# A change to a kernel

A Trainium2 kernel in raw Bass. Each change is traced through the code before it is run; then its result is given, and at the end why.

## The inputs

From the reference program:

~~~python
D_MODEL = 1024
BATCH = 1
SEQ = 256
DEPTH = 1
N_MIXERS = 3
CONF_CONV_WIDTH = 31
POOL_WINDOWS = (2, 4, 8, 16)
POOL_GROUPS = len(POOL_WINDOWS)
POOL_GROUP_DIM = D_MODEL // POOL_GROUPS
SHORT_CONV_WIDTH = 3
FFN_CONV_WIDTH = 3
D_FF = 2816
RMS_EPS = 1e-6
LN_EPS = 1e-5
N_A = (DEPTH + N_MIXERS - 1) // N_MIXERS
N_B = (DEPTH + N_MIXERS - 2) // N_MIXERS
N_C = (DEPTH + N_MIXERS - 3) // N_MIXERS
DEPTH_2 = 2
CHUNK = 64
N_MEM = 256
HEAD_DIM = 64
MIX_WIDTH = (D_MODEL * 3) // 4
N_MIX_HEADS = MIX_WIDTH // HEAD_DIM
MEM_WIDTH = D_MODEL - MIX_WIDTH
N_MEM_HEADS = MEM_WIDTH // HEAD_DIM
DECAY_LORA = 64
AAA_LORA = 64
GATE_LORA = 128
Q_BLOCK = 128
N_MIXERS_2 = 2
N_RWKV = (DEPTH_2 + 1) // 2
N_SB = DEPTH_2 // 2
ALPHA = (2 * DEPTH_2) ** 0.25
BETA = (8 * DEPTH_2) ** -0.25
LNX_EPS = 64e-5
RWKV_SHIFT = 3 * MIX_WIDTH + DECAY_LORA + AAA_LORA + GATE_LORA
RWKV_IN = RWKV_SHIFT + MEM_WIDTH
SB_IN = 3 * MIX_WIDTH + MEM_WIDTH
_drawn_inputs = setup_inputs
def setup_inputs(seed=0):
    out = dict(first_inputs(seed))
    for name, value in second_inputs(seed + 1).items():
        if name != "x":
            out[name + "_2"] = value
    return out
def setup_inputs(seed=0):
    import zlib
    import numpy as np
    out = dict(_drawn_inputs(seed))
    spreads = {}
    factors = {'norm_pre_mix': 3.3,
     'norm_post_mix': 3.123,
     'norm_post_ffn': 3.879,
     'a_pw1_b': 7.69,
     'a_dw_b': 4.049,
     'a_ln_g': 2.985,
     'a_ln_b': 8.0,
     'a_pw2_b': 5.195,
     'f_dw_b': 6.976,
     'rwkv_w_up_2': 8.0,
     'rwkv_k_k_2': 4.919,
     'rwkv_k_a_2': 2.982,
     'rwkv_lnx_g_2': 8.0,
     'rwkv_lnx_b_2': 8.0}
    for name, (base, spread) in spreads.items():
        noise = np.random.default_rng([zlib.crc32(name.encode()), seed]).standard_normal(out[name].shape)
        drawn = base * np.exp(spread * noise) if base else spread * noise
        out[name] = __import__('jax').numpy.asarray(drawn.astype(out[name].dtype))
    for name, factor in factors.items():
        out[name] = (out[name] * factor).astype(out[name].dtype)
    return out
~~~

## The kernel

This version passes the check below. Parts that the changes do not touch are left out, as marked.

~~~python
import math
from contextlib import ExitStack
import concourse.bass as bass
from concourse import mybir
F32 = mybir.dt.float32
F32R = mybir.dt.float32r
ALU = mybir.AluOpType
ACT = mybir.ActivationFunctionType
AX_X = mybir.AxisListType.X
P = 128
SEQ, D, DFF = 256, 1024, 2816
NT = SEQ // P
# ... lines 13 to 15 left out
SHIFTS = 4
# ... lines 17 to 31 left out
SHIFT_LEN = SEQ + TAPS - SHIFTS
# ... lines 33 to 36 left out
        self.sem, self.total, self.count, self.todo = sem, 0, {}, []
# ... lines 38 to 51 left out
        self.sem, self.n = sem, 0
# ... lines 53 to 56 left out
    def step(self, eng, ins):
        self.mark(ins)
        eng.wait_ge(self.sem, self.n)
class Ring:
# ... lines 61 to 75 left out
    def split_hi(self, act, g):
# ... lines 77 to 79 left out
        act.activation(self.parts[:, g % 2, 0], self.raw[:, g % 2], ACT.Copy).then_inc(self.hi_done, 1)
# ... lines 81 to 148 left out
def build_program(nc, A, out):
    with ExitStack() as ctx:
        def sb(name, shape, dt=F32):
            return ctx.enter_context(nc.sbuf_tensor(name, shape, dt))
        def sem(name):
            return ctx.enter_context(nc.semaphore(name))
# ... lines 155 to 202 left out
        dve_steps, act_steps, pool_steps = Steps(sem("dve_steps")), Steps(sem("act_steps")), Steps(sem("pool_steps"))
# ... lines 204 to 217 left out
            eng.dma_start(rows[:, slot], vec.partition_broadcast(P)).then_inc(rows_loaded, 16)
        def loads(sp, name, n_a, n_b=0):
            for g in range(sec[name] + 2, sec[name] + 2 + n_a):
                ring_a.load(sp, g)
        def rms_root(act, t, src, junk, total, root):
            act_steps.step(act, act.activation(junk, src, ACT.Square, accum_out=stats[:, t, total:total + 1]))
            act.activation(stats[:, t, root:root + 1], stats[:, t, total:total + 1], ACT.Sqrt, bias=eps[:, 0:1],
                           scale=1.0 / D).then_inc(root_done[t], 1)
        X_PARTS = [(0, 0, KD), (1, 0, KD // 2), (1, KD // 2, KD)]
        def turn_x_pe(pe):
            for part in X_PARTS:
                t, k0, k1 = part
                pe.wait_ge(dve_out.sem, dve_out.at(("x", part)))
                for k in range(k0, k1):
                    ins = pe.transpose(turned_tok[:, t, k], x_tok[:, t, k * P:(k + 1) * P], ident[:])
                ins.then_inc(turned_done.up(part), 1)
        def first_hi(act):
            act.wait_ge(turned_done.sem, turned_done.at(X_PARTS[0]))
            act.activation(actT[:, 0, :, 0:P], turned_tok[:, 0], ACT.Copy).then_inc(act_out.up("hi"), 1)
        def first_lo(dve):
            dve.wait_ge(act_out.sem, act_out.at("hi"))
            dve_steps.step(dve, dve.tensor_tensor(actT[:, 1, :, 0:P], turned_tok[:, 0],
                                                  actT[:, 0, :, 0:P].bitcast(F32), ALU.subtract))
        def take_x():
            turned_at = [turned_done.at(part) for part in X_PARTS[1:]]
            def on_act(act):
                for h in range(2):
                    act.wait_ge(turned_done.sem, turned_at[h])
                    act.activation(actT[:, 0, 4 * h:4 * h + 4, P:SEQ], turned_tok[:, 1, 4 * h:4 * h + 4],
                                   ACT.Copy).then_inc(input_hi.up(h), 1)
            def on_dve(dve):
                for h in range(2):
                    dve.wait_ge(input_hi.sem, input_hi.at(h))
                    dve.tensor_tensor(actT[:, 1, 4 * h:4 * h + 4, P:SEQ], turned_tok[:, 1, 4 * h:4 * h + 4],
                                      actT[:, 0, 4 * h:4 * h + 4, P:SEQ].bitcast(F32),
                                      ALU.subtract).then_inc(input_lo.up(h), 1)
            return on_act, on_dve
        def wait_input(pe, k):
            if k % 4 == 0:
                pe.wait_ge(input_lo.sem, input_lo.at(k // 4))
        def expect_input():
            input_hi.events([0, 1])
            input_lo.events([0, 1])
        def first_block():
            mods, u_pad, taps_w, shifted, conv, sq, sig, rstd, modp, yb, stat32, sel, mask32 = carve(
                (MOD_SLOTS, ACH), (2, PAD + SEQ + 2), (2, QUAD * TAPS), (2 * 4, SHIFT_LEN), (KD, SEQ), (KD, SEQ),
                (2, SEQ), (SEQ,), (2, MOD_COLS), (NT, D), (KD, QUAD), (P,), (QUAD,))
            hT = sq
            xn = conv.rearrange("p k t -> p (k t)").rearrange("p (t d) -> p t d", t=NT)
            junk = sq.rearrange("p k t -> p (k t)").rearrange("p (t d) -> p t d", t=NT)
            csilu, csig = small[:, 0:KD], small[:, KD:2 * KD]
            mem_raw = b_raw[:].rearrange("p a n -> p (a n)")
            mem_parts = b_parts[:].rearrange("p a b n -> p (a b n)").rearrange("p (s n) -> p s n", s=2)
            memT = [mem_parts[:, s].rearrange("p (k m) -> p k m", k=KD) for s in range(2)]
            taps = [taps_w[:, b].rearrange("p (k c) -> p k c", c=QUAD) for b in range(2)]
            quad = [slice(q * QUAD, (q + 1) * QUAD) for q in range(4)]
            g_pw1, g_mem, g_pw2 = sec["pw1"], sec["mem_kv"], sec["pw2"]
            g_next, b_next = sec["ffn"], sec["ffn", "B"]
            x_loaded, mem_loaded, row_loaded = sem("x_loaded"), sem("mem_loaded"), sem("row_loaded")
            gates_loaded = sem("gates_loaded")
            mod_loaded = [sem(f"mod_loaded{s}") for s in range(MOD_SLOTS)]
            mod_used, mod_taken, mod_posted, post_read = (sem(n) for n in ("mod_used", "mod_taken", "mod_posted",
                                                                         "post_read"))
            cond_ready, cond_sig = sem("cond_ready"), sem("cond_sig")
# ... lines 282 to 288 stand in the diff
                                                                            "std_done"))
            normal_done, silu_done, silu_lo = sem("normal_done"), sem("silu_done"), sem("silu_lo")
            first_half, x_done = sem("first_half"), sem("x_done")
            h_turned, h_hi, h_affine = ([sem(f"{n}{t}") for t in range(NT)] for n in ("h_turned", "h_hi", "h_affine"))
            def unit_chunks(u):
                return [2 * u, 2 * u + 1] if u < 8 else [8 + u]
            def mod_bank(i):
                return 2 + i % 2 if i < 8 else (6, 3)[i % 2] if i < 20 else 4 + i % 2
            def post_bank(u):
                return 1 if u < 4 else 7
            def load_mod(sp, i):
                if i >= MOD_SLOTS:
                    sp.wait_ge(mod_used, i - MOD_SLOTS + 1)
                sp.dma_start(mods[:, i % MOD_SLOTS], A["mod_w"][MOD_ORDER[i]]).then_inc(mod_loaded[i % MOD_SLOTS], 16)
            def mod_sum(pe, i):
                pe.wait_ge(mod_loaded[i % MOD_SLOTS], 16 * (i // MOD_SLOTS + 1))
                if i >= 2:
                    pe.wait_ge(mod_taken, i - 1)
                for k in range(KD):
                    ins = pe.matmul(ps[quad[k % 4], mod_bank(i), 0:MOD_COLS], stat32[:, k],
                                    mods[:, i % MOD_SLOTS, k * MOD_COLS:(k + 1) * MOD_COLS], start=k < 4, stop=k >= 4)
                ins.then_inc(mod_used, 1)
            def mod_take(act, i):
                act.wait_ge(mod_used, i + 1)
                if i >= 2:
                    act.wait_ge(mod_posted, (i - 2) // 2 + 1 if i < 18 else i - 9)
                act.activation(modp[:, i % 2], ps[:, mod_bank(i), 0:MOD_COLS], ACT.Copy).then_inc(mod_taken, 1)
            def mod_post(pe, u):
                pe.wait_ge(mod_taken, unit_chunks(u)[-1] + 1)
                if 0 < u < 12:
                    pe.wait_ge(post_read, u)
                for s, i in enumerate(unit_chunks(u)):
                    if u < 8:
                        for h in range(2):
                            ins = pe.matmul(ps[:, post_bank(u), MOD_COLS + 2 * s + h:MOD_COLS + 2 * s + h + 1],
                                            modp[:, i % 2, h * P:(h + 1) * P], sel[:, 0:1], start=True, stop=True)
                    else:
                        c = u - 12
                        out_ = ps[:, 7, MOD_COLS:512] if u < 12 else \
                            ps[:, 6 + c // 2, (c % 2) * MOD_COLS:(c % 2 + 1) * MOD_COLS]
                        ins = pe.matmul(out_, sel, modp[:, i % 2], start=True, stop=True)
                ins.then_inc(mod_posted, 1)
            def mod_columns(dve, u):
                sh, scl, norm = ("mod_sh_m", "mod_sc_m", "norm_pre_mix") if u < 4 else \
                    ("mod_sh_f", "mod_sc_f", "norm_pre_ffn")
                k, row = 2 * (u % 4), 2 * (u // 4)
                pair = slice(k, k + 2)
                posted = ps[:, post_bank(u), MOD_COLS:MOD_COLS + 4]
                dve.wait_ge(mod_posted, u + 1)
                dve_steps.mark(dve.tensor_tensor(mod_cols[:, row, pair], posted[:, 0:2], cols(sh, KD)[:, pair], ALU.add))
                dve_steps.step(dve, dve.tensor_tensor(mod_cols[:, row + 1, pair], posted[:, 2:4], cols(scl, KD)[:, pair],
                                                      ALU.add))
                dve.scalar_tensor_tensor(mod_cols[:, row + 1, pair], mod_cols[:, row + 1, pair], 1.0,
                                         cols(norm, KD)[:, pair], ALU.add, ALU.mult).then_inc(post_read, 1)
            def mod_gate(dve, u):
                c = slice((u - 8) * MOD_COLS, (u - 7) * MOD_COLS)
                dve.wait_ge(mod_posted, u + 1)
                if u == 8:
# ... lines 347 to 357 stand in the diff
                def _(sp):
                    sp.dma_start(x_tok[:], A["x"][0].rearrange("(t p) d -> p t d", p=P)).then_inc(x_loaded, 16)
                    sp.dma_start(par[:], A["par"]).then_inc(params_loaded, 16)
                    for i in range(4):
                        load_mod(sp, i)
                    ring_a.load(sp, g_pw1)
                    for i in range(4, 8):
                        load_mod(sp, i)
                    ring_a.load(sp, g_pw1 + 1)
                    load_mod(sp, 8)
                    load_mod(sp, 9)
                    ring_a.load(sp, g_pw1 + 2)
# ... lines 370 to 396 stand in the diff
                        ring_a.load(sp, g_pw2 + g)
                    sp.wait_ge(mem_lo, 1)
                    for g in range(2):
                        ring_b.load(sp, b_next + g)
                @block.gpsimd
                def _(pool):
                    pool_steps.step(pool, pool.memset(ident[:], 0.0))
                    pool_steps.step(pool, pool.affine_select(out=ident[:], in_=ident[:], compare_op=ALU.not_equal, fill=1.0,
                                                             base=0, pattern=[[-1, P]], channel_multiplier=1))
                    for i, v in enumerate((RMS_EPS, LN_EPS, LNX_EPS)):
                        pool_steps.step(pool, pool.memset(eps[:, i:i + 1], v))
                    pool_steps.step(pool, pool.memset(stat32, 0.0))
                    pool_steps.step(pool, pool.memset(sel, 0.0))
                    for q in range(4):
                        pool_steps.step(pool, pool.memset(sel[q * QUAD:q * QUAD + 1], 1.0))
                        pool_steps.step(pool, pool.tensor_copy(mask32[quad[q]], ident[quad[q], quad[q]]))
                    pool_steps.step(pool, pool.memset(u_pad[:, :, 0:PAD], 0.0))
                    pool_steps.step(pool, pool.memset(u_pad[:, :, PAD + SEQ:PAD + SEQ + 2], 0.0))
                    pool_steps.step(pool, pool.memset(ones_mean[:], 1.0 / D))
                    pool_steps.step(pool, pool.memset(head_ones[:], 0.0))
                    for h in range(2):
                        pool_steps.step(pool, pool.memset(head_ones[h * HD:(h + 1) * HD, h * HD:(h + 1) * HD], 1.0))
                    constants_at.append(pool_steps.n)
                    pool.wait_ge(params_loaded, 16)
                    for j in range(KD):
                        if j >= 2:
                            pool.wait_ge(conv_pe, j - 1)
                        weights = cols("a_dw_t", TAPS * KD)[:, j * TAPS:(j + 1) * TAPS]
# ... lines 425 to 436 stand in the diff
                                               ALU.subtract).then_inc(mem_lo, 1)
                    ring_a.split_lo(pool, g_next)
                constants = constants_at[0]
                @block.scalar
                def _(act):
                    def conv_out(j):
                        act.wait_ge(conv_pe, j + 1)
                        act.activation(conv[:, j], ps[:, j % 2, 0:SEQ], ACT.Identity, bias=col("a_dw_b", j))\
                           .then_inc(conv_act, 1)
                    act.wait_ge(pool_steps.sem, constants)
                    act.wait_ge(x_loaded, 16)
                    for t in range(NT):
                        rms_root(act, t, x_tok[:, t], junk[:, t], 0, 1)
                    act.wait_ge(params_loaded, 16)
                    act.activation(csig, cols("c", KD), ACT.Sigmoid).then_inc(cond_sig, 1)
                    act.wait_ge(xn_turned, 2)
                    for u in range(4):
                        for i in unit_chunks(u):
                            mod_take(act, i)
                        if u == 2:
                            ring_a.split_hi(act, g_pw1)
                        act.wait_ge(post_read, u + 1)
                        for k in range(2 * u, 2 * u + 2):
# ... lines 460 to 470 stand in the diff
                            act.wait_ge(mem_loaded, 16)
                            act.activation(mem_parts[:, 0], mem_raw, ACT.Copy).then_inc(mem_hi, 1)
                        ring_a.wait_used(act, g_pw1 + j)
                        act.activation(sig[:, j % 2], ps[:, 4 + j % 2, SEQ:2 * SEQ], ACT.Sigmoid,
                                       bias=col("a_pw1_b", KD + j)).then_inc(sig_done, 1)
# ... lines 476 to 482 stand in the diff
                    ring_a.split_hi(act, g_mem + 1)
                    conv_out(KD - 1)
                    for k in range(KD):
                        act.wait_ge(centred, k + 1)
                        act.activation(sq[:, k], conv[:, k], ACT.Square).then_inc(squared, 1)
                    ring_a.wait_used(act, g_mem)
                    act.activation(memkT[:], ps[:, 4, :].rearrange("p (n m) -> p n m", n=2), ACT.Copy)
                    ring_a.split_hi(act, g_pw2)
                    act.wait_ge(var_pe, 1)
                    act.activation(rstd, ps[:, 6, 0:SEQ], ACT.Sqrt, bias=eps[:, 1:2]).then_inc(std_done, 1)
                    for q in range(4):
                        act.wait_ge(normal_done, q + 1)
                        for k in range(2 * q, 2 * q + 2):
                            ins = act.activation(conv[:, k], conv[:, k], ACT.Silu, bias=col("a_ln_b", k),
                                                 scale=col("a_ln_g", k))
                        ins.then_inc(silu_done, 1)
                    ring_a.wait_used(act, g_mem + 1)
                    act_steps.mark(act.activation(memv[:], ps[:, 7, :].rearrange("p (n m) -> p n m", n=2), ACT.Copy))
                    for c in range(1, 4):
                        ring_a.split_hi(act, g_pw2 + c)
                    act.activation(stats[:, 0, 15:16], eps[:, 0:1], ACT.Sqrt)
                    def x_root(t):
                        act.wait_ge(x_done, t + 1)
                        rms_root(act, t, x_tok[:, t], yb[:, t], 0, 1)
                    act.wait_ge(first_half, 1)
                    rms_root(act, 0, acc[0], junk[:, 0], 3, 4)
                    squared_at.append(act_steps.n)
                    x_root(0)
                    ring_a.wait_used(act, g_pw2 + 3)
                    rms_root(act, 1, acc[1], junk[:, 1], 3, 4)
                    squared_at.append(act_steps.n)
                    ring_a.split_hi(act, g_next)
                    for i in (20, 21):
                        mod_take(act, i)
                    x_root(1)
                    for t in range(NT):
                        w = slice(t * P, (t + 1) * P)
                        act.wait_ge(h_turned[t], 1)
                        for k in range(4):
                            ins = act.activation(hT[:, k, w], turned_first[t][:, k], ACT.Identity,
                                                 bias=mod_cols[:, 2, k:k + 1], scale=mod_cols[:, 3, k:k + 1])
                        act_steps.step(act, ins)
                        act.activation(actT[:, 0, 0:4, w], hT[:, 0:4, w], ACT.Copy).then_inc(h_hi[t], 1)
                        if t == 0:
                            for i in (22, 23):
                                mod_take(act, i)
                @block.tensor
                def _(pe):
                    def project(j, n, ks):
                        for k in ks:
                            if j == 0 and n == 0 and k % 2 == 0:
                                pe.wait_ge(input_done, k // 2 + 1)
                            w = [ring_a.part(g_pw1 + j, s, n * BCH + k * P, n * BCH + k * P + P) for s in range(2)]
                            ins = mm3(pe, ps[:, 4 + j % 2, n * SEQ:(n + 1) * SEQ], w,
                                      [actT[:, s, k] for s in range(2)], k == 0, k == KD - 1)
                        return ins
                    def convolve(j):
# ... lines 540 to 548 stand in the diff
                                                shifted[:, 4 * (j % 2) + q, SHIFTS * b:SHIFTS * b + SEQ], start=b == 0,
                                                stop=b == TAPS // SHIFTS - 1)
                        ins.then_inc(conv_pe, 1)
                    def mean(j):
                        pe.wait_ge(conv_act, j + 1)
                        return pe.matmul(ps[:, 2, 0:SEQ], ones_mean[:], conv[:, j], start=j == 0, stop=j == KD - 1)
                    pe.wait_ge(pool_steps.sem, constants)
                    for t in range(NT):
                        pe.wait_ge(xn_done, t + 1)
                        for k in range(KD):
                            ins = pe.transpose(turned[:, k, t * P:(t + 1) * P], xn[:, t, k * P:(k + 1) * P], ident[:])
                        ins.then_inc(xn_turned, 1)
                    pe.wait_ge(cond_ready, 1)
                    for u in range(4):
                        for i in unit_chunks(u):
                            mod_sum(pe, i)
                        if u < 3:
                            mod_post(pe, u)
                    ring_a.wait_split(pe, g_pw1)
                    project(0, 0, [0, 1])
                    mod_post(pe, 3)
                    project(0, 0, range(2, KD))
                    project(0, 1, range(KD)).then_inc(ring_a.used, 1)
                    for j in range(1, KD):
                        ring_a.wait_split(pe, g_pw1 + j)
                        if j >= 2:
                            pe.wait_ge(u_done, j - 1)
                        project(j, 0, range(KD))
                        project(j, 1, range(KD)).then_inc(ring_a.used, 1)
                        unit = PAIR_STEPS.get(j, GATE_STEPS.get(j))
                        for i in unit_chunks(unit):
                            mod_sum(pe, i)
                        if j >= 2:
                            mean(j - 2)
                        convolve(j - 1)
                        mod_post(pe, unit)
                    mod_sum(pe, unit_chunks(11)[0])
                    mean(KD - 2)
                    convolve(KD - 1)
                    mod_post(pe, 11)
                    ring_a.wait_split(pe, g_mem)
                    pe.wait_ge(mem_lo, 1)
                    for n in range(2):
                        for k in range(KD):
                            w = [ring_a.part(g_mem, s, k * 256 + n * P, k * 256 + n * P + P) for s in range(2)]
                            ins = mm3(pe, ps[:, 4, n * NMEM:(n + 1) * NMEM], w, [memT[s][:, k] for s in range(2)],
                                      k == 0, k == KD - 1)
                        if n == 0:
                            mean(KD - 1).then_inc(mean_pe, 1)
                    ins.then_inc(ring_a.used, 1)
                    ring_a.wait_split(pe, g_mem + 1)
                    pe.wait_ge(post_read, 12)
                    for t in range(2):
                        for k in range(KD):
                            w = [ring_a.part(g_mem + 1, s, k * 256, k * 256 + 256) for s in range(2)]
                            ins = mm3(pe, ps[:, 7, t * 256:(t + 1) * 256],
                                      [memT[s][:, k, t * P:(t + 1) * P] for s in range(2)], w, k == 0, k == KD - 1)
                        if t == 0:
                            for k in range(KD):
                                pe.wait_ge(squared, k + 1)
                                var = pe.matmul(ps[:, 6, 0:SEQ], ones_mean[:], sq[:, k], start=k == 0, stop=k == KD - 1)
                            var.then_inc(var_pe, 1)
                    ins.then_inc(ring_a.used, 1)
# ... lines 612 to 614 left out
                                w = [ring_a.part(g_pw2 + c, s, (k % 2) * D + n * 512, (k % 2) * D + n * 512 + 512)
                                     for s in range(2)]
                                ins = mm3(pe, acc[t][:, n * 512:(n + 1) * 512],
                                          [actT[:, s, k, t * P:(t + 1) * P] for s in range(2)], w, False, k == KD - 1)
                        return ins
                    pe.wait_ge(gates_loaded, 64)
                    for t in range(NT):
                        for n in range(2):
                            pe.matmul(acc[t][:, n * 512:(n + 1) * 512], sel[0:1], rows[0:1, 1, n * 512:(n + 1) * 512],
                                      start=True, stop=False)
                    for c in range(2):
                        ring_a.wait_split(pe, g_pw2 + c)
                        pe.wait_ge(silu_lo, c + 1)
                        pw2(c, 0)
                        pw2(c, 1).then_inc(ring_a.used, 1)
                    for c in range(2, 4):
                        ring_a.wait_split(pe, g_pw2 + c)
                        pe.wait_ge(silu_lo, c + 1)
                        ins = pw2(c, 0)
                    ins.then_inc(first_half, 1)
                    pw2(2, 1).then_inc(ring_a.used, 1)
                    pw2(3, 1).then_inc(ring_a.used, 1)
                    def turn_first(t):
                        pe.wait_ge(xn_done, 3 + t)
                        for k in range(KD):
                            ins = pe.transpose(turned_first[t][:, k], xn[:, t, k * P:(k + 1) * P], ident[:])
                        ins.then_inc(h_turned[t], 1)
                    mod_sum(pe, 20)
                    mod_sum(pe, 21)
                    turn_first(0)
                    pe.wait_ge(act_steps.sem, memv_at)
                    mod_post(pe, 12)
                    mod_post(pe, 13)
                    mod_sum(pe, 22)
                    mod_sum(pe, 23)
                    turn_first(1)
                    mod_post(pe, 14)
                    mod_post(pe, 15)
                @block.vector
                def _(dve):
                    def scaled(t, n, at):
                        dve.wait_ge(root_done[t], n)
                        dve_steps.step(dve, dve.reciprocal(stats[:, t, at + 1:at + 2], stats[:, t, at:at + 1]))
                    for t in range(NT):
                        scaled(t, 1, 1)
                        dve.tensor_scalar(xn[:, t], x_tok[:, t], stats[:, t, 2:3], None, ALU.mult).then_inc(xn_done, 1)
                    dve.wait_ge(cond_sig, 1)
                    dve_steps.step(dve, dve.tensor_tensor(csilu, cols("c", KD), csig, ALU.mult))
                    dve.wait_ge(pool_steps.sem, constants)
                    dve.tensor_copy(stat32[:, :, 0], csilu).then_inc(cond_ready, 1)
                    for u in range(4):
                        mod_columns(dve, u)
                        if u == 2:
                            ring_a.split_lo(dve, g_pw1)
                        dve.wait_ge(affine_done, u + 1)
                        pair = slice(2 * u, 2 * u + 2)
                        dve_steps.step(dve, dve.tensor_copy(actT[:, 0, pair], hT[:, pair]))
                        dve.tensor_tensor(actT[:, 1, pair], hT[:, pair], actT[:, 0, pair].bitcast(F32),
                                          ALU.subtract).then_inc(input_done, 1)
                    for j in range(KD):
                        ring_a.split_lo(dve, g_pw1 + j + 1)
                        dve.wait_ge(sig_done, j + 1)
                        if j >= 2:
# ... lines 678 to 687 stand in the diff
                            mod_gate(dve, GATE_STEPS[j])
                    ring_a.split_lo(dve, g_mem + 1)
                    mod_gate(dve, 11)
                    dve.wait_ge(mean_pe, 1)
                    for k in range(KD):
                        dve.tensor_tensor(conv[:, k], conv[:, k], ps[:, 2, 0:SEQ], ALU.subtract).then_inc(centred, 1)
                    ring_a.split_lo(dve, g_pw2)
                    dve.wait_ge(std_done, 1)
                    dve_steps.step(dve, dve.reciprocal(rstd, rstd))
                    def normal(q):
                        pair = slice(2 * q, 2 * q + 2)
                        if q == 0:
                            dve.wait_ge(squared, KD)
                        dve.tensor_tensor(conv[:, pair], conv[:, pair],
                                          rstd.unsqueeze(1).to_broadcast([P, 2, SEQ]), ALU.mult).then_inc(normal_done, 1)
                    def split_silu(q):
                        pair = slice(2 * q, 2 * q + 2)
                        dve.wait_ge(silu_done, q + 1)
                        dve_steps.step(dve, dve.tensor_copy(actT[:, 0, pair], conv[:, pair]))
                        dve.tensor_tensor(actT[:, 1, pair], conv[:, pair], actT[:, 0, pair].bitcast(F32),
                                          ALU.subtract).then_inc(silu_lo, 1)
                    normal(0)
                    normal(1)
                    split_silu(0)
                    normal(2)
                    split_silu(1)
                    normal(3)
                    split_silu(2)
                    split_silu(3)
                    for c in range(1, 4):
                        ring_a.split_lo(dve, g_pw2 + c)
                    def gated_y(t):
                        dve.wait_ge(act_steps.sem, squared_at[t])
                        dve_steps.step(dve, dve.tensor_tensor(yb[:, t], acc[t], gate_m[:], ALU.mult))
                    def updated(t):
                        scaled(t, 2, 4)
                        dve.scalar_tensor_tensor(x_tok[:, t], yb[:, t], stats[:, t, 5:6], x_tok[:, t], ALU.mult,
                                                 ALU.add).then_inc(x_done, 1)
                    def normed(t):
                        scaled(t, 3, 1)
                        if t == 0:
                            dve.wait_ge(silu_lo, 4)
                        dve.tensor_scalar(xn[:, t], x_tok[:, t], stats[:, t, 2:3], None, ALU.mult).then_inc(xn_done, 1)
                    def turned_in(t):
                        w = slice(t * P, (t + 1) * P)
                        dve.wait_ge(h_turned[t], 1)
                        for k in range(4, KD):
                            ins = dve.tensor_scalar(hT[:, k, w], turned_first[t][:, k], mod_cols[:, 3, k:k + 1],
                                                    mod_cols[:, 2, k:k + 1], ALU.mult, ALU.add)
                        dve_steps.step(dve, ins)
                        dve_steps.step(dve, dve.tensor_copy(actT[:, 0, 4:KD, w], hT[:, 4:KD, w]))
                        dve_steps.mark(dve.tensor_tensor(actT[:, 1, 4:KD, w], hT[:, 4:KD, w],
                                                         actT[:, 0, 4:KD, w].bitcast(F32), ALU.subtract))
                        dve.wait_ge(h_hi[t], 1)
                        dve_steps.mark(dve.tensor_tensor(actT[:, 1, 0:4, w], hT[:, 0:4, w],
                                                         actT[:, 0, 0:4, w].bitcast(F32), ALU.subtract))
                    gated_y(0)
                    updated(0)
                    normed(0)
                    gated_y(1)
                    updated(1)
                    turned_in(0)
                    normed(1)
# ... lines 751 to 758 left out
        def ffn_stage(name, conv, norm_rows, turn_x, next_a, next_b, take):
# ... lines 760 to 783 left out
            with nc.Block() as block:
# ... lines 785 to 808 left out
                def split_a(act, dve, q, j):
                    if act is not None:
                        act.wait_ge(ring_a.loaded[q], j * 32 + (la[q] + 32))
                        act.wait_ge(ring_a.used, count(sa, q, j, 2))
                        act.activation(a_parts[:, q, 0], a_raw[:, q], ACT.Copy).then_inc(ring_a.hi_done, 1)
# ... lines 814 to 817 left out
                def split_b(act, lo, q, j):
                    if act is not None:
                        act.wait_ge(ring_b.loaded[q], j * 16 + (lb[q] + 16))
                        act.wait_ge(ring_b.used, count(sb_, q, j, 2))
                        act.activation(b_parts[:, q, 0], b_raw[:, q], ACT.Copy).then_inc(ring_b.hi_done, 1)
# ... lines 823 to 1076 left out
        def mem_probsT_act(act, probsT):
            act.wait_ge(mem_pe.sem, mem_pe.at("probsT"))
            act.activation(probsT[:, 0:4], turned[:, 0:4], ACT.Copy).then_inc(mem_act.up("probsT"), 1)
        def mem_hi_act(act):
            act.wait_ge(mem_pe.sem, mem_pe.at("out"))
            act.activation(actT[:, 0, 6:8], ps[:, 6:8, 0:SEQ], ACT.Copy).then_inc(mem_act.up("hi"), 1)
# ... lines 1083 to 1151 left out
        def rwkv_stages(take):
# ... lines 1153 to 1178 left out
            with nc.Block() as block:
# ... lines 1180 to 1187 left out
                def _(pool):
                    def select(view, base, cm, pattern):
                        pool_steps.step(pool, pool.affine_select(out=view, in_=view, compare_op=ALU.is_ge, fill=0.0,
                                                                 base=base, pattern=pattern, channel_multiplier=cm))
                    pool_steps.step(pool, pool.memset(mk[:, 0:9], 0.0))
                    for l in range(6):
                        b = 1 << l
                        view = level_mask[l].rearrange("p (B h w) -> p B h w", h=2, w=b)[:, :, 1]
                        pool_steps.step(pool, pool.memset(view, 1.0))
# ... lines 1197 to 1199 left out
                    pool_steps.step(pool, pool.memset(view, 1.0))
                    select(view, -1, 1, [[-2, P // 2]])
                    select(view, 1, -1, [[2, P // 2]])
                    for m, base in ((below, -1), (upto, 0)):
                        view = m.rearrange("p (c w) -> p c w", w=CHUNK)
                        pool_steps.step(pool, pool.memset(m, 1.0))
                        select(view, base, -1, [[CHUNK, 2], [1, CHUNK]])
                        select(view, 0, 1, [[-CHUNK, 2], [0, CHUNK]])
                    for h in range(2):
                        r = slice(h * HD, (h + 1) * HD)
                        if h:
                            pool_steps.step(pool, pool.tensor_copy(mk[r, 0:9, 0:HD], mk[r, 0:9, HD:P]))
                        pool_steps.step(pool, pool.tensor_copy(mk[r, 9, 0:HD], ident[r, r]))
                    pool_steps.step(pool, pool.memset(reset, 1.0))
                    pool_steps.step(pool, pool.memset(reset.rearrange("p (c w) -> p c w", w=CHUNK)[:, :, 0:1], 0.0))
                masks_made = pool_steps.n
# ... lines 1216 to 1253 left out
                def _(act):
                    take[0](act)
                    act.wait_ge(dve_out.sem, dve_out.at("mu"))
                    for c in range(1, 13):
# ... lines 1258 to 1268 left out
                        if c == 2:
                            act.activation(mqT, ps[:, 4:6, 0:SEQ], ACT.Copy, scale=HD ** -0.5)\
                               .then_inc(mem_act.up("queries"), 1)
                        for n in range(2 if c >= 3 else 0):
                            m = z_tile[2 * (c - 3) + n]
                            act.activation(z[:, m], ps[:, (c - 3) % 4, n * SEQ:(n + 1) * SEQ],
                                           ACT.Copy, scale=one_minus_mu[:, m:m + 1]).then_inc(act_out.up(("z", m)), 1)
# ... lines 1276 to 1280 left out
                        elif c == 6:
                            for m in range(MT6):
                                ins = act.activation(KK[:, m], K[:, m], ACT.Copy, scale=col("k_k", m))
# ... lines 1284 to 1294 left out
                def _(dve):
# ... lines 1296 to 1299 left out
                    for c in range(1, 13):
# ... lines 1301 to 1327 left out
                        if c == 12:
                            dve.wait_ge(norm_act.sem, norm_act.at("decay"))
                            dve.wait_ge(pool_steps.sem, masks_made)
# ... lines 1331 to 1387 left out
        def rwkv_core(R, K, V, Q, BB, BON, CUM, KK, lowg, g_up, w_end, level_mask, pair_mask, below, upto, ident2,
# ... lines 1389 to 1465 left out
            with nc.Block() as block:
# ... lines 1467 to 1599 left out
                def _(act):
# ... lines 1601 to 1617 left out
                    for T in range(NT):
                        for i in range(2):
                            act.wait_ge(pe_out.sem, pe_out.at(("tr", T, i)))
                            two = ps[:, 2 * i:2 * i + 2, :].rearrange("p b n -> p (b n)")
                            act.activation(tok[i], two[:, 0:C], ACT.Copy).then_inc(act_out.up(("tok", T, i)), 1)
                        for p in range(2):
# ... lines 1624 to 1626 left out
                            act.activation(LT[:, p], bank(p), ACT.Copy).then_inc(act_out.up(("LT", T, p)), 1)
                        for p in range(2):
                            act.wait_ge(pe_out.sem, pe_out.at(("LkV", T, p)))
                            act.activation(LkV[:, p], bank(6 + p), ACT.Copy).then_inc(act_out.up(("LkV", T, p)), 1)
                        for l in LV:
                            for p in range(2):
                                act.wait_ge(pe_out.sem, pe_out.at((("Z", l), T, p)))
                                act.activation(Z[:, p], bank(p), ACT.Copy).then_inc(act_out.up((("Z", l), T, p)), 1)
# ... lines 1635 to 1642 left out
                        for c in range(2):
                            act.wait_ge(pe_out.sem, pe_out.at(("A1", T, c)))
                            act.activation(A1[:, c], bank(c), ACT.Copy).then_inc(act_out.up(("A1", T, c)), 1)
                        for p in range(2):
                            act.wait_ge(pe_out.sem, pe_out.at(("U0", T, p)))
                            act.activation(U[:, p], bank(6 + p), ACT.Copy).then_inc(act_out.up(("U0", T, p)), 1)
                        for c in range(2):
                            if not first_chunk(T, c):
                                for p in range(2):
# ... lines 1652 to 1654 left out
                                    act.activation(O[half[c], :, p], bank(p)[half[c]], ACT.Copy)\
# ... lines 1656 to 1660 left out
                    act.activation(actT[:, 0, 0:MT6], V, ACT.Copy).then_inc(act_out.up("hi"), 1)
# ... lines 1662 to 1774 left out
        def stick_stages(take):
# ... lines 1776 to 1787 left out
            with nc.Block() as block:
# ... lines 1789 to 1793 left out
                def _(pool):
                    pool_steps.mark(pool.memset(ones, 1.0))
                    pool_steps.mark(pool.memset(before, 1.0))
                    pool_steps.step(pool, pool.memset(not_before, 1.0))
                    pool_steps.step(pool, pool.affine_select(out=before, in_=before, compare_op=ALU.is_gt, fill=0.0,
                                                             base=0, pattern=[[-1, P]], channel_multiplier=1))
                    pool_steps.step(pool, pool.affine_select(out=not_before, in_=not_before, compare_op=ALU.is_ge,
# ... lines 1801 to 1829 left out
                def _(act):
                    take[0](act)
                    for c in range(1, 11):
# ... lines 1833 to 1844 left out
                        ins = act.activation(dst, src, ACT.Copy, scale=scale)
# ... lines 1846 to 1869 left out
            with nc.Block() as block:
# ... lines 1871 to 1906 left out
                def _(act):
# ... lines 1908 to 1918 left out
                    for m in range(MT6):
                        act.wait_ge(pe_out.sem, pe_out.at(("attT", m)))
                        b = 4 + 2 * (m % 2)
                        act.activation(attT[:, m % 2], ps[:, b:b + 2, 0:W], ACT.Copy)\
# ... lines 1923 to 1926 left out
                        act.activation(actT[:, 0, m].rearrange("p (t n) -> p t n", t=NT),
                                       ps[:, b:b + 2, W:512], ACT.Copy).then_inc(act_out.up(("hi", m)), 1)
# ... lines 1929 to 2000 left out
def kernel(**inputs):
# ... lines 2002 to 2009 left out
    laid["a_dw_t"] = padded.reshape(TAPS // SHIFTS, SHIFTS, KD, 4, QUAD).transpose(2, 3, 0, 1, 4).reshape(-1)
# ... lines 2011 to 2022 left out
~~~

## The check

Each version is built for the chip and then run in the instruction-level simulator with its race detector on. The run must end, and the outputs must be finite and agree with the reference within bounds. A version can fail by a data race, a semaphore race, a deadlock, NaN or inf, wrong values, a read of memory that it has not written, or a refusal by the build. The simulator fills memory that was never written with NaN and refuses most reads of bytes that still belong to an earlier tile.

## Change 1, to the kernel above

~~~diff
--- before.py
+++ after.py
@@ -282,7 +282,7 @@
             xn_done, xn_turned = sem("xn_done"), sem("xn_turned")
             affine_done, input_done = sem("affine_done"), sem("input_done")
             sig_done, u_done, taps_made = sem("sig_done"), sem("u_done"), sem("taps_made")
-            shift_act, shift_dve, shift_pool = sem("shift_act"), sem("shift_dve"), sem("shift_pool")
+            shift_loaded = [sem(f"shift_loaded{b}") for b in range(2)]
             conv_pe, conv_act = sem("conv_pe"), sem("conv_act")
             mem_hi, mem_lo = sem("mem_hi"), sem("mem_lo")
             mean_pe, centred, squared, var_pe, std_done = (sem(n) for n in ("mean_pe", "centred", "squared", "var_pe",
@@ -347,11 +347,14 @@
                     dve.wait_ge(gates_loaded, 64)
                 dve_steps.step(dve, dve.tensor_tensor(gate_m[:, c], ps[:, 7, MOD_COLS:512], gate_m[:, c], ALU.add))
                 dve.tensor_tensor(gate_m[:, c], gate_m[:, c], rows[:, 0, c], ALU.mult).then_inc(post_read, 1)
-            SHIFTS_BY = {"act": [(0, 1), (1, 2), (2, 3), (3, 0)], "dve": [(0, 0), (1, 1), (2, 2), (3, 3), (0, 3), (1, 0)],
-                         "pool": [(2, 1), (3, 2), (0, 2), (1, 3), (2, 0), (3, 1)]}
             def shift_views(j, q, a):
                 return (shifted[a * QUAD:(a + 1) * QUAD, 4 * (j % 2) + q],
                         u_pad[q * QUAD:(q + 1) * QUAD, j % 2, a:a + SHIFT_LEN])
+            def load_shifts(sp, j):
+                sp.wait_ge(u_done, j + 1)
+                for q in range(4):
+                    for a in range(SHIFTS):
+                        sp.dma_start(*shift_views(j, q, a)).then_inc(shift_loaded[j % 2], 16)
             PAIR_STEPS, GATE_STEPS = {1: 4, 2: 5, 3: 6, 4: 7}, {5: 8, 6: 9, 7: 10, 8: 11}
             with nc.Block() as block:
                 @block.sync
@@ -370,27 +373,35 @@
                     load_mod(sp, 10)
                     load_mod(sp, 11)
                     ring_a.load(sp, g_pw1 + 3)
+                    load_shifts(sp, 0)
                     sp.dma_start(mem_raw.rearrange("p (k m) -> p k m", k=KD),
                                  A["mem_2"].rearrange("(k p) m -> p k m", p=P)).then_inc(mem_loaded, 16)
                     load_mod(sp, 12)
                     load_mod(sp, 13)
                     ring_a.load(sp, g_pw1 + 4)
+                    load_shifts(sp, 1)
                     load_mod(sp, 14)
                     load_mod(sp, 15)
                     ring_a.load(sp, g_pw1 + 5)
+                    load_shifts(sp, 2)
                     sp.dma_start(rows[:, 0], A["norm_post_mix"][0].partition_broadcast(P)).then_inc(gates_loaded, 16)
                     sp.dma_start(rows[:, 1], A["a_pw2_b"][0].partition_broadcast(P)).then_inc(gates_loaded, 16)
                     sp.dma_start(gate_m[:], A["mod_b"][0, 2 * D:3 * D].partition_broadcast(P)).then_inc(gates_loaded, 16)
                     sp.dma_start(gate_f[:], A["mod_b"][0, 5 * D:6 * D].partition_broadcast(P)).then_inc(gates_loaded, 16)
                     load_mod(sp, 16)
                     ring_a.load(sp, g_pw1 + 6)
+                    load_shifts(sp, 3)
                     load_mod(sp, 17)
                     ring_a.load(sp, g_pw1 + 7)
+                    load_shifts(sp, 4)
                     load_mod(sp, 18)
                     ring_a.load(sp, g_mem)
+                    load_shifts(sp, 5)
                     load_mod(sp, 19)
                     ring_a.load(sp, g_mem + 1)
+                    load_shifts(sp, 6)
                     ring_a.load(sp, g_pw2)
+                    load_shifts(sp, 7)
                     for i in range(20, 24):
                         load_mod(sp, i)
                     for g in range(1, 6):
@@ -425,12 +436,6 @@
                         pool.tensor_tensor(taps[j % 2], mask32.unsqueeze(1).to_broadcast([P, TAPS, QUAD]),
                                            weights.unsqueeze(2).to_broadcast([P, TAPS, QUAD]),
                                            ALU.mult).then_inc(taps_made, 1)
-                        pool.wait_ge(u_done, j + 1)
-                        pool.wait_ge(taps_made, j + 1)
-                        for q, a in SHIFTS_BY["pool"][:-1]:
-                            pool_steps.step(pool, pool.tensor_copy(*shift_views(j, q, a)))
-                        pool.tensor_copy(*shift_views(j, *SHIFTS_BY["pool"][-1])).then_inc(shift_pool, 1)
-                        pool.wait_ge(shift_pool, j + 1)
                         if j == 5:
                             pool.wait_ge(mem_hi, 1)
                             pool.tensor_tensor(mem_parts[:, 1], mem_raw, mem_parts[:, 0].bitcast(F32),
@@ -460,11 +465,6 @@
                             ins = act.activation(hT[:, k], turned[:, k], ACT.Identity, bias=mod_cols[:, 0, k:k + 1],
                                                  scale=mod_cols[:, 1, k:k + 1])
                         ins.then_inc(affine_done, 1)
-                    def shifts(j):
-                        act.wait_ge(u_done, j + 1)
-                        for q, a in SHIFTS_BY["act"]:
-                            ins = act.activation(*shift_views(j, q, a), ACT.Copy)
-                        ins.then_inc(shift_act, 1)
                     for j in range(KD):
                         ring_a.split_hi(act, g_pw1 + j + 1)
                         if j == 4:
@@ -476,7 +476,6 @@
                         if j:
                             for i in unit_chunks(PAIR_STEPS.get(j, GATE_STEPS.get(j))):
                                 mod_take(act, i)
-                        shifts(j)
                         if j:
                             conv_out(j - 1)
                     mod_take(act, unit_chunks(11)[0])
@@ -540,9 +539,7 @@
                         if j >= 2:
                             pe.wait_ge(conv_act, j - 1)
                         pe.wait_ge(taps_made, j + 1)
-                        pe.wait_ge(shift_act, j + 1)
-                        pe.wait_ge(shift_dve, j + 1)
-                        pe.wait_ge(shift_pool, j + 1)
+                        pe.wait_ge(shift_loaded[j % 2], 16 * 4 * SHIFTS * (j // 2 + 1))
                         for b in range(TAPS // SHIFTS):
                             for q in range(4):
                                 ins = pe.matmul(ps[quad[q], j % 2, 0:SEQ], taps[j % 2][:, q * (TAPS // SHIFTS) + b],
@@ -678,10 +675,6 @@
                             dve.wait_ge(conv_pe, j - 1)
                         dve.scalar_tensor_tensor(u_pad[:, j % 2, PAD:PAD + SEQ], ps[:, 4 + j % 2, 0:SEQ],
                                                  col("a_pw1_b", j), sig[:, j % 2], ALU.add, ALU.mult).then_inc(u_done, 1)
-                        dve.wait_ge(u_done, j + 1)
-                        for q, a in SHIFTS_BY["dve"]:
-                            ins = dve.tensor_copy(*shift_views(j, q, a))
-                        ins.then_inc(shift_dve, 1)
                         if j in PAIR_STEPS:
                             mod_columns(dve, PAIR_STEPS[j])
                         elif j in GATE_STEPS:
~~~

### Trace

**Step 1. The diff, hunk by hunk.**
- Hunk 1: `shift_act`, `shift_dve`, `shift_pool` go; `shift_loaded` is a list of two semaphores.
- Hunk 2: `SHIFTS_BY` goes; `load_shifts(sp, j)` waits `u_done` and issues 16 DMAs from `u_pad` to `shifted`.
- Hunk 3: the sync queue gains `load_shifts` 0 to 7 between other loads.
- Hunk 4: Pool loses its waits on `u_done`, `taps_made` and `shift_pool`, and six copies per j.
- Hunks 5 and 6: ACT loses `shifts(j)` with its `u_done` wait.
- Hunk 7: `convolve(j)` waits `shift_loaded[j % 2]` at `16 * 4 * SHIFTS * (j // 2 + 1)`.
- Hunk 8: DVE loses its self-wait on `u_done` and six copies.

**Step 2. Semaphore counts.** `load_shifts` issues 4 × 4 = 16 DMAs of +16, so 256 per j on `shift_loaded[j % 2]`. For j=0 and 1 the wait is 256; j=4: 768; j=6 and 7: 1024. Could increments of j+2 fill the count for j? `load_shifts(j+2)` waits `u_done` at j+3. That increment comes from DVE after `dve.wait_ge(conv_pe, j - 1)`, which at iteration j+2 means `conv_pe >= j+1`, so `convolve(j)` is complete and its wait long met. The DMA page of the Trainium skill warns that two in-flight DMAs sharing a semaphore make intermediate values meaningless. Here the 16 share one, but the wait is for their full sum, so no partial value is trusted.

**Step 3. Do the DMAs read finished bytes?** The source is `u_pad[q*32.., j%2, a:a+SHIFT_LEN]`, written by DVE's `scalar_tensor_tensor(...).then_inc(u_done, 1)` and, in the pad columns, by Pool memsets. The sync queue waits `u_done` at j+1, an increment on completion. The memsets precede `constants_at.append(pool_steps.n)`, and DVE executes `dve.wait_ge(pool_steps.sem, constants)` before `cond_ready`, hence before every `u_done`. Both writers are ordered before the read.

**Step 4. Overwriting `u_pad` and `shifted`.** At j=2 DVE writes `u_pad[:, 0]` again while the DMAs of j=0 might still read it. Is that closed? `conv_pe >= 1` means `convolve(0)` ran, after `shift_loaded[0] >= 256`, so all 16 transfers landed. `shifted[.., 4*(j%2)+q]` at j=2 replaces what `convolve(0)` reads; `u_done` 3 follows `conv_pe` 1. The same holds at j=5 (`conv_pe` 4, `convolve(3)`) and j=7 (`conv_pe` 6, `convolve(5)`). Destinations of the 16 DMAs differ in (a, q), so they do not overlap each other.

**Step 5. Operand legality.** Each DMA is `[32, SHIFT_LEN]` to `[32, SHIFT_LEN]`, SBUF to SBUF, from partitions q*32 to a*32, partition in dim 0 and a contiguous last dim. The DMA page allows a plain copy from SP but not a cast. `u_pad` and `shifted` come from one `carve(...)` call that takes only shapes, and the matmul reads `shifted` without a bitcast, so one dtype is indicated, though `carve` itself is left out. PSUM is not touched. The matmul reads columns up to 4·(TAPS/4 − 1) + SEQ = SHIFT_LEN, on four quadrants a = 0..3, all written.

**Step 6. Can the sync queue block itself?** Each `load_shifts` wait holds up all later loads, so each needs its `u_done` to depend only on earlier ones.
- j=0: `u_done` 1 needs `project(0)`, `split_lo` of pw1+1 and the sigmoid; pw1 to pw1+3 are issued earlier. The pw1+3 load, taking the slot of pw1+1, needs that split at DVE j=0, before `u_done`.
- PE at j=1 runs `project(1)`, `mod_sum` 8 and 9 (loaded earlier), then `convolve(0)`.
- j=1: `u_done` 2 needs pw1+1 and the split of pw1+2, both earlier. `load_mod` 12 and 13 need `mod_used` from PE j=1 or j=2, before `convolve(1)`. MOD_SLOTS is left out, but loads 20 to 23 precede pw2 groups that PE needs before `mod_sum(20)`, so load 23 needs `mod_used` of at most 20, giving at least 4 slots.
- j=4: `u_done` 5 needs `mod_columns(6)` at DVE j=3 (`mod_posted` 7, after `convolve(2)`), `project(4)` and `conv_pe` 3. Load pw1+7 needs the split of pw1+5, at DVE j=4 before `u_done`. Load 17 needs at most `mod_used` 14, PE j=3.
- j=5: DVE j=5 needs `sig_done` 6 and `conv_pe` 4, from `convolve(3)`. ACT's `mem_loaded` wait at j=4 uses a DMA issued after `load_shifts(0)`, already out.
- `gates_loaded` 64, for `mod_gate(8)` at DVE j=5, is issued before `load_shifts(3)`.

**Step 7. The last trip.** `ring_a.load(sp, g_pw2)` stands before `load_shifts(sp, 7)`. If `load` waited for PE's use of `g_mem`, this would hang, because the memory matmuls follow `convolve(7)`. `Ring.load` is left out. What is printed shows raw and parts as separate buffers: `split_hi` reads `raw[:, g % 2]` into `parts`, and PE reads `part`. The raw slot is therefore free after the two splits of `g_mem`, at ACT and DVE j=7 before `u_done` 8. The analogous `split_a` puts the `used` wait on the split, which fits. On that reading no cycle arises, though the unseen line keeps some doubt.

**Step 8. What the removed waits protected on ACT.** ACT writes `sig[:, j % 2]` while DVE may read the value of j−2. The lost `u_done` wait did order this. Another path remains: `ring_a.wait_used(act, g_pw1 + j)` follows `project(j)`, and PE did `pe.wait_ge(u_done, j - 1)`, so DVE's read at j−2 is done. PSUM bank 4 + j%2 is guarded by that same PE wait. `conv_out` keeps its `conv_pe` wait and `mod_take` its own.

**Step 9. Bank 4 after the loop.** The memory matmuls write `ps[:, 4]`, last read at j=6 by DVE. PE at j=7 waits only `u_done` 6. `convolve(7)` then waits `shift_loaded[1] >= 1024`, reachable only after `load_shifts(7)` saw `u_done` 8. The bank is released.

**Step 10. Pool and DVE without their waits.** Pool writes `taps[j % 2]`; j+2 waits `conv_pe` j+1, and `convolve(j)` waited `taps_made` j+1, so both WAW and WAR are ordered. Adjacent trips use different buffers, so the GPSIMD page's warning about unsynchronised cores meets no dependency here. At j=5 the `mem_lo` subtraction still waits `mem_hi`, raised by ACT at j=4. The number of Pool steps drops, but `constants` is captured earlier and `masks_made` reads `pool_steps.n` at build. DVE after `u_done` runs `mod_columns` or `mod_gate`, which touch neither `u_pad` nor `sig`. No printed line still names a deleted semaphore or `SHIFTS_BY`.

**Step 11. Weighing.** No race, stale read, illegal operand or unmet wait was found. The riskiest new access is the DMA read of `u_pad[:, j % 2]` against DVE's rewrite two trips later, closed by `dve.wait_ge(conv_pe, j - 1)` together with `pe.wait_ge(shift_loaded[j % 2], ...)`. The remaining doubts are the unseen `Ring.load` ahead of `load_shifts(sp, 7)` and the unseen `carve`. The forecast is a pass.

Verdict before the run: it passes the check (chance of passing: 86 in 100).

### Result

The version passed the check. It also gave the right result on a Trainium2 chip.

## Why change 1 passed

A near version failed with a semaphore race:

~~~text
SemaphoreRace: PE (I-831) waits for semaphore $156 shift_loaded >= 256, which can be met by SP (I-85) (incremented it to 16), SP (I-86) (incremented it to 32), SP (I-87) (incremented it to 48), SP (I-88) (incremented it to 64), SP (I-89) (incremented it to 80), SP (I-90) (incremented it to 96), SP (I-91) (incremented it to 112), SP (I-92) (incremented it to 128), SP (I-93) (incremented it to 144), SP (I-94) (incremented it to 160), SP (I-95) (incremented it to 176), SP (I-96) (incremented it to 192), SP (I-97) (incremented it to 208), SP (I-98) (incremented it to 224), SP (I-99) (incremented it to 240), SP (I-100) (incremented it to 256) and also by SP (I-86) (incremented it to 32), SP (I-87 [cut]
~~~

From that version to this one:

~~~diff
--- before.py
+++ after.py
@@ -283,5 +283,5 @@
             affine_done, input_done = sem("affine_done"), sem("input_done")
             sig_done, u_done, taps_made = sem("sig_done"), sem("u_done"), sem("taps_made")
-            shift_loaded = sem("shift_loaded")
+            shift_loaded = [sem(f"shift_loaded{b}") for b in range(2)]
             conv_pe, conv_act = sem("conv_pe"), sem("conv_act")
             mem_hi, mem_lo = sem("mem_hi"), sem("mem_lo")
@@ -355,5 +355,5 @@
                 for q in range(4):
                     for a in range(SHIFTS):
-                        sp.dma_start(*shift_views(j, q, a)).then_inc(shift_loaded, 16)
+                        sp.dma_start(*shift_views(j, q, a)).then_inc(shift_loaded[j % 2], 16)
             PAIR_STEPS, GATE_STEPS = {1: 4, 2: 5, 3: 6, 4: 7}, {5: 8, 6: 9, 7: 10, 8: 11}
             with nc.Block() as block:
@@ -540,5 +540,5 @@
                             pe.wait_ge(conv_act, j - 1)
                         pe.wait_ge(taps_made, j + 1)
-                        pe.wait_ge(shift_loaded, 16 * 4 * SHIFTS * (j + 1))
+                        pe.wait_ge(shift_loaded[j % 2], 16 * 4 * SHIFTS * (j // 2 + 1))
                         for b in range(TAPS // SHIFTS):
                             for q in range(4):
~~~

The easiest place to break was the count PE waits for. `load_shifts(sp, j)` starts 16 DMAs of +16, so each j adds 256. Nothing orders the increments of the DMAs of j=1 behind those of j=0: on DVE `dve.wait_ge(conv_pe, j - 1)` applies only from j=2, and `load_shifts` waits only for `u_done`. Both sets can be in flight together, and the DMA page says DMAs started on one engine need not complete in order.

With a single `shift_loaded`, a wait for 256 could be met while a transfer of j=0 was missing, by increments from j=1. The near version's message says this of PE (I-831): 256 can be met by SP (I-85) to SP (I-100), "and also by" a set that begins at SP (I-86). The rest is cut; that set likely leaves out I-85 and takes in a DMA of j=1.

`shift_loaded[j % 2]` with `16 * 4 * SHIFTS * (j // 2 + 1)` removes the choice. The next DMAs on the same semaphore belong to j+2. They wait for `u_done` j+3, which DVE raises after `conv_pe` j+1, so after `convolve(j)` met its full count.

The rule (an increment that a wait does not count must be ordered after the wait or after the increments that it counts) fits the message, and the DMA page has its ground (DMAs in flight together sharing a semaphore can fill each other's count).

The trace in hindsight. The forecast was right. Step 2 decided it: 256 per j, waits of 256, 768 and 1024, and the chain from `load_shifts(j+2)` through `conv_pe >= j+1` to `convolve(j)`. It treated j+2 but did not spell out that j and j+1 overlap, which is what the second semaphore is for.



Step 7 rested on the left-out `Ring.load`, and step 5 on the left-out `carve`. The pass shows that `ring_a.load(sp, g_pw2)` ahead of `load_shifts(sp, 7)` makes no cycle and that the DMA operands were accepted; the chip run separately gave the right result.

To carry over. When engine copies become DMAs counted on a semaphore, check whether the next trip's DMAs can be in flight before the current trip's wait is met; if so, and if nothing orders their increments after those of the current trip, both trips must not count on one semaphore, unless the wait is for the full sum of both.
